# A change to a kernel

A Trainium2 kernel in Tile. Each change is traced through the code before it is run; then its result is given, and at the end why.

## The inputs

From the reference program:

~~~python
D_MODEL = 1024
BATCH = 1
SEQ = 256
DEPTH = 2
RMS_EPS = 1e-6
SSD_WIDTH = D_MODEL
SSD_HEAD_DIM = 64
SSD_HEADS = SSD_WIDTH // SSD_HEAD_DIM
SSD_GROUPS = 2
SSD_HEADS_PER_GROUP = SSD_HEADS // SSD_GROUPS
SSD_STATE = 64
SSD_CONV = 4
SSD_CHUNK = 128
SSD_CONV_DIM = SSD_WIDTH + 2 * SSD_GROUPS * SSD_STATE
GLA_HEADS = 8
GLA_VALUE_WIDTH = D_MODEL
GLA_KEY_WIDTH = D_MODEL // 2
GLA_HEAD_K = GLA_KEY_WIDTH // GLA_HEADS
GLA_HEAD_V = GLA_VALUE_WIDTH // GLA_HEADS
GLA_GATE_RANK = 16
GLA_GATE_NORMALIZER = 16.0
GLA_CHUNK = 64
EVEN_SPLITS = (SSD_WIDTH, SSD_CONV_DIM, SSD_HEADS, GLA_KEY_WIDTH, GLA_KEY_WIDTH, GLA_VALUE_WIDTH, GLA_GATE_RANK, GLA_VALUE_WIDTH)
EVEN_IN_WIDTH = sum(EVEN_SPLITS)
EVEN_MIX_WIDTH = SSD_WIDTH + GLA_VALUE_WIDTH
MOBA_HEADS = 16
MOBA_HEAD_DIM = 64
MOBA_WIDTH = MOBA_HEADS * MOBA_HEAD_DIM
MOBA_BLOCK = 256
MOBA_TOPK = 3
MOBA_Q_CHUNK = 32
ODD_IN_WIDTH = 4 * MOBA_WIDTH
N_EVEN = (DEPTH + 1) // 2
N_ODD = DEPTH // 2
def setup_inputs(seed: int = 0) -> dict:
    key = jax.random.key(seed)
    ks = jax.random.split(key, 20)
    nrm = jax.random.normal
    f32 = jnp.float32
    dt_init = jnp.exp(jax.random.uniform(ks[6], (N_EVEN, SSD_HEADS), f32, np.log(1e-3), np.log(1e-1)))
    return {
        'x': nrm(ks[0], (BATCH, SEQ, D_MODEL), f32),
        'even_norm': 1.0 + 0.02 * nrm(ks[1], (N_EVEN, D_MODEL), f32),
        'even_w_in': nrm(ks[2], (N_EVEN, D_MODEL, EVEN_IN_WIDTH), f32) * D_MODEL ** -0.5,
        'even_conv_w': nrm(ks[3], (N_EVEN, SSD_CONV, SSD_CONV_DIM), f32) * SSD_CONV ** -0.5,
        'even_conv_b': 0.02 * nrm(ks[4], (N_EVEN, SSD_CONV_DIM), f32),
        'even_a_log': jnp.log(jax.random.uniform(ks[5], (N_EVEN, SSD_HEADS), f32, 1.0, 16.0)),
        'even_dt_bias': dt_init + jnp.log(-jnp.expm1(-dt_init)),
        'even_d_skip': 1.0 + 0.1 * nrm(ks[7], (N_EVEN, SSD_HEADS), f32),
        'even_ssd_norm': 1.0 + 0.02 * nrm(ks[8], (N_EVEN, SSD_WIDTH), f32),
        'even_gate_w2': nrm(ks[9], (N_EVEN, GLA_GATE_RANK, GLA_KEY_WIDTH), f32) * GLA_GATE_RANK ** -0.5,
        'even_gate_b': 0.1 * nrm(ks[10], (N_EVEN, GLA_KEY_WIDTH), f32),
        'even_gla_norm': 1.0 + 0.02 * nrm(ks[11], (N_EVEN, GLA_HEAD_V), f32),
        'even_w_out': nrm(ks[12], (N_EVEN, EVEN_MIX_WIDTH, D_MODEL), f32) * EVEN_MIX_WIDTH ** -0.5,
        'odd_norm': 1.0 + 0.02 * nrm(ks[13], (N_ODD, D_MODEL), f32),
        'odd_w_in': nrm(ks[14], (N_ODD, D_MODEL, ODD_IN_WIDTH), f32) * D_MODEL ** -0.5,
        'odd_w_out': nrm(ks[15], (N_ODD, MOBA_WIDTH, D_MODEL), f32) * MOBA_WIDTH ** -0.5,
        'final_norm': 1.0 + 0.02 * nrm(ks[16], (D_MODEL,), f32),
    }
def setup_inputs(seed=0):
    import zlib
    import numpy as np
    out = dict(_drawn_inputs(seed))
    spreads = {}
    factors = {'even_conv_b': 4.038,
     'even_ssd_norm': 5.808,
     'even_gate_b': 3.917,
     'even_gla_norm': 7.981,
     'odd_norm': 8.0,
     'final_norm': 2.857}
    for name, (base, spread) in spreads.items():
        noise = np.random.default_rng([zlib.crc32(name.encode()), seed]).standard_normal(out[name].shape)
        drawn = base * np.exp(spread * noise) if base else spread * noise
        out[name] = jnp.asarray(drawn.astype(out[name].dtype))
    for name, factor in factors.items():
        out[name] = (out[name] * factor).astype(out[name].dtype)
    return out
~~~

## The kernel

This version passes the check below.

~~~python
import heapq
from contextlib import ExitStack
import numpy as np
import concourse.bass as bass
import concourse.tile as tile
from concourse import mybir
from concourse._compat import with_exitstack
F32 = mybir.dt.float32
F32R = mybir.dt.float32r
AF = mybir.ActivationFunctionType
ALU = mybir.AluOpType
AX = mybir.AxisListType
P = 128
T = 256
D = 1024
KB = D // P
EPS = 1e-6
NEG = -1e30
NW = 7
ORDER_B = (8, 9, 0, 10, 1, 11, 2, 12, 3, 13, 4, 14, 5, 15, 6, 16, 7, 17)
C_EN, C_SN, C_ON = 0, 8, 16
C_CW, C_CB, C_GB, C_DS, C_GN = 24, 64, 74, 78, 86
C_DTB, C_AL = 87, 103
C_N = 119
M_ID, M_TRI, M_MASK = 0, 128, 384
M_N = 768
@with_exitstack
def trunk(ctx, tc, xT_d, x_d, cst_d, mat_d, gw2_d, fn_d, wa_d, wb_d, wc_d, wv_d, wp_d, wf_d, out_d):
    nc = tc.nc
    V, S, G, TE = nc.vector, nc.scalar, nc.gpsimd, nc.tensor
    cpool = ctx.enter_context(tc.tile_pool(name="consts", bufs=1))
    wraw = ctx.enter_context(tc.tile_pool(name="wraw", bufs=4))
    whi = ctx.enter_context(tc.tile_pool(name="whi", bufs=NW))
    wlo = ctx.enter_context(tc.tile_pool(name="wlo", bufs=NW))
    big = ctx.enter_context(tc.tile_pool(name="big", bufs=1))
    tmp = ctx.enter_context(tc.tile_pool(name="tmp", bufs=2))
    sm = ctx.enter_context(tc.tile_pool(name="sm", bufs=2))
    psg = ctx.enter_context(tc.tile_pool(name="psg", bufs=4, space=bass.MemoryType.PSUM))
    psm = ctx.enter_context(tc.tile_pool(name="psm", bufs=4, space=bass.MemoryType.PSUM))
    ctx.enter_context(tc.manual_schedule(engines={mybir.EngineType.PE}))
    def pg(name):
        return psg.tile([P, 512], F32, name=name, tag="g")
    def pm(name):
        return psm.tile([P, 512], F32, name=name, tag="m")
    def fetch(src, kbs, cols, name):
        raw = wraw.tile([P, kbs, cols], F32, name="r_" + name, tag="raw")
        nc.sync.dma_start(raw, src)
        return raw
    def split(raw, kbs, cols, name):
        hi = whi.tile([P, kbs, cols], F32R, name="h_" + name, tag="hi")
        lo = wlo.tile([P, kbs, cols], F32R, name="l_" + name, tag="lo")
        S.activation(hi, raw, AF.Copy)
        V.tensor_sub(lo, raw, hi.bitcast(F32))
        return hi, lo
    pieces, index, got, raws = [], {}, [], []
    def plan(key, src, kbs, cols):
        index[key] = len(pieces)
        pieces.append((key, src, kbs, cols))
    def prefetch(end):
        for j in range(len(got), min(len(pieces), end)):
            k_, src, kbs, cols = pieces[j]
            name = "_".join(str(q_) for q_ in k_)
            if j >= len(raws):
                raws.append(fetch(src, kbs, cols, name))
            got.append(split(raws[j], kbs, cols, name))
    def need(key, oldest=None):
        i = index[key]
        prefetch(index[oldest or key] + NW)
        return got[i]
    def plan_tm(name, src):
        for q_ in range(4):
            plan((name, q_), src[:, 2 * q_:2 * q_ + 2, :], 2, src.shape[2])
    for k0, n_ in ((0, 1), (1, 1), (2, 2), (4, 2), (6, 2)):
        plan(("a0", k0), wa_d[0][:, k0:k0 + n_, :], n_, 416)
    for j in ORDER_B:
        plan(("b", j), wb_d[j], KB, P)
    for c in range(1, 5):
        plan_tm(f"a{c}", wa_d[c])
    for j in range(18, 26):
        plan(("b", j), wb_d[j], KB, P)
    for n in range(2):
        plan_tm(f"c1{n}", wc_d[n, 1])
    for n in range(2):
        plan_tm(f"c0{n}", wc_d[n, 0])
    for n in range(2):
        plan_tm(f"v{n}", wv_d[n])
    for j in range(24):
        plan(("p", j), wp_d[j], KB, P)
    for n in range(2):
        plan_tm(f"f{n}", wf_d[n])
    clock = {"now": 0.0, "seq": 0}
    waiting = []
    def spend(ns):
        clock["now"] += ns
    def spawn(gen, delay=0.0):
        clock["seq"] += 1
        heapq.heappush(waiting, (clock["now"] + delay, clock["seq"], gen))
    def step():
        _, _, gen = heapq.heappop(waiting)
        try:
            spawn(gen, next(gen))
        except StopIteration:
            pass
    def due():
        while waiting and waiting[0][0] <= clock["now"]:
            step()
    def drain():
        while waiting:
            clock["now"] = max(clock["now"], waiting[0][0])
            step()
    def mm(out, lhsT, rhs, start=True, stop=True):
        m, n = lhsT.shape[-1], 1
        for d_ in rhs.shape[1:]:
            n *= d_
        TE.matmul(out, lhsT, rhs, start=start, stop=stop)
        spend(max(m / 1.2, n / 2.4) if lhsT.dtype == F32R else 2 * max(m / 1.2, n / 1.2))
    def tr(out, in_):
        TE.transpose(out, in_, ident)
        spend(107)
    def mm3(ps, ahi, alo, bhi, blo, first, last):
        mm(ps, ahi, bhi, first, False)
        mm(ps, ahi, blo, False, False)
        mm(ps, alo, bhi, False, last)
        due()
    xT = big.tile([P, KB, T], F32, name="xT", tag="xT")
    cst = cpool.tile([P, C_N], F32, name="cst")
    mat = cpool.tile([P, M_N], F32, name="mat")
    gw2 = cpool.tile([16, 512], F32, name="gw2")
    nc.scalar.dma_start(cst, cst_d)
    j = 0
    for k0, n_ in ((0, 1), (1, 1), (2, 2), (4, 2), (6, 2)):
        nc.sync.dma_start(xT[:, k0:k0 + n_, :], xT_d[:, k0:k0 + n_, :])
        if j < 4:
            k_, src, kbs, cols = pieces[j]
            raws.append(fetch(src, kbs, cols, "_".join(str(q_) for q_ in k_)))
            j += 1
    ident = mat[:, M_ID:M_ID + P]
    tri = [mat[:, M_TRI + P * i:M_TRI + P * i + P] for i in range(2)]
    mask = mat[:, M_MASK:M_MASK + 3 * P]
    ones = cpool.tile([P, 1], F32, name="ones")
    mhalf = cpool.tile([P, 2], F32, name="mhalf")
    V.memset(ones, 1.0)
    V.memset(mhalf, -0.5)
    scanm = big.tile([P, 16, 64], F32, name="scanm", tag="s3")
    G.memset(scanm, 1.0)
    G.memset(scanm[:, :, 0:1], 0.0)
    hhi = big.tile([P, KB, T], F32R, name="hhi", tag="hhi")
    hlo = big.tile([P, KB, T], F32R, name="hlo", tag="hlo")
    xsq = big.tile([P, KB, T], F32, name="xsq", tag="y")
    for kb in range(KB):
        en = cst[:, C_EN + kb:C_EN + kb + 1]
        V.tensor_scalar(hhi[:, kb, :], xT[:, kb, :], en, None, op0=ALU.mult)
        V.scalar_tensor_tensor(hlo[:, kb, :], xT[:, kb, :], en, hhi[:, kb, :].bitcast(F32),
                               op0=ALU.mult, op1=ALU.subtract)
    prefetch(1)
    prefetch(2)
    for k4 in range(4):
        S.activation(xsq[:, 2 * k4:2 * k4 + 2, :], xT[:, 2 * k4:2 * k4 + 2, :], AF.Square)
    for w in (4, 2, 1):
        G.tensor_tensor(xsq[:, 0:w, :], xsq[:, 0:w, :], xsq[:, w:2 * w, :], op=ALU.add)
    def rms_from_sum(ss, n, width, name):
        v = sm.tile([P, n], F32, name=name + "_v", tag=name + "_v")
        r = sm.tile([P, n], F32, name=name, tag=name)
        V.tensor_scalar(v, ss, 1.0 / width, EPS, op0=ALU.mult, op1=ALU.add)
        G.tensor_tensor(r, v, mhalf[:, 0:n], op=ALU.pow)
        return r
    def colsum(sq, name):
        ps = pm(name)
        for tt in range(2):
            mm(ps[:, tt:tt + 1], sq[:, tt * P:tt * P + P], ones)
        return ps
    def row_bcast(cols, name):
        ps = pm(name)
        for tt, c in enumerate(cols):
            tr(ps[:, tt * P:tt * P + P], c.to_broadcast([P, P]))
        return ps
    rb = cpool.tile([P, T], F32, name="rb")
    rhalf = cpool.tile([P, 2], F32, name="rhalf")
    env = {}
    v = big.tile([P, 2, D], F32, name="v", tag="v")
    gs = big.tile([P, 2, D], F32, name="gs", tag="gs")
    dtr = sm.tile([P, 2, 16], F32, name="dtr", tag="dtr", bufs=1)
    glr = sm.tile([P, 2, 16], F32, name="glr", tag="glr", bufs=1)
    def tm_evac(c, tt, ps):
        r = env["rcol"][:, tt:tt + 1]
        lo, hi = c * 416 - 32, c * 416 + 416 - 32
        if c == 0:
            V.scalar_tensor_tensor(dtr[:, tt, :], ps[:, 0:16], r, cst[:, C_DTB:C_DTB + 16], op0=ALU.mult, op1=ALU.add)
            V.tensor_scalar(glr[:, tt, :], ps[:, 16:32], r, None, op0=ALU.mult)
        vlo, vhi = max(lo, 0), min(hi, D)
        if vhi > vlo:
            S.activation(v[:, tt, vlo:vhi], ps[:, vlo - lo:vhi - lo], AF.Copy, scale=r)
        glo, ghi = max(lo - D, 0), hi - D
        if ghi > glo:
            n = ghi - glo
            th = tmp.tile([P, 416], F32, name=f"gth{c}_{tt}", tag="t2")
            src = ps[:, glo + D - lo:ghi + D - lo]
            S.activation(th[:, 0:n], src, AF.Tanh, scale=rhalf[:, tt:tt + 1])
            V.scalar_tensor_tensor(gs[:, tt, glo:ghi], th[:, 0:n], 1.0, src, op0=ALU.add, op1=ALU.mult)
    def gemm_tm(name, hi8, lo8, cols, outs, cuts=((0, 2), (2, 2), (4, 2), (6, 2))):
        for q_, (k0, n_) in enumerate(cuts):
            hi, lo = need((name, k0 if name == "a0" else q_))
            for tt in range(2):
                for j in range(n_):
                    kb = k0 + j
                    mm3(outs[tt][:, 0:cols], hi8[:, kb, tt * P:tt * P + P], lo8[:, kb, tt * P:tt * P + P],
                        hi[:, j, :], lo[:, j, :], kb == 0, kb == KB - 1)
    def gemm_a(c):
        ps = [pg(f"pa{c}_{tt}") for tt in range(2)]
        cuts = ((0, 1), (1, 1), (2, 2), (4, 2), (6, 2)) if c == 0 else ((0, 2), (2, 2), (4, 2), (6, 2))
        gemm_tm(f"a{c}", hhi, hlo, 416, ps, cuts)
        return ps
    def gemm_fm(key, hi8, lo8, name):
        hi, lo = need(key)
        ps = pg(name)
        for kb in range(KB):
            mm3(ps[:, 0:T], hi[:, kb, :], lo[:, kb, :], hi8[:, kb, :], lo8[:, kb, :], kb == 0, kb == KB - 1)
        return ps[:, 0:T]
    def gemm_b(blk):
        return gemm_fm(("b", blk), hhi, hlo, f"pb{blk}")
    def st(name):
        return sm.tile([P, 2, 16], F32, name=name, tag=name, bufs=1)
    na, se, sd, s1, s2, sp, mx, dt, dta = (st(n) for n in ("na", "se", "sd", "s1", "s2", "sp", "mx", "dt", "dta"))
    cwh = cpool.tile([P, 50], F32, name="cwh")
    ea = cpool.tile([P, 16], F32, name="ea")
    acs = st("acs")
    nacs = st("nacs")
    glT = cpool.tile([16, T], F32, name="glT")
    gab = big.tile([P, 4, T], F32, name="gab", tag="s0")
    gmn = big.tile([P, 4, T], F32, name="gmn", tag="s1")
    gcs = big.tile([P, 16, 64], F32, name="gcs", tag="s2")
    flat = lambda a: a.rearrange("p a b -> p (a b)")
    def co_first(ps):
        env["rcol"] = rcol = rms_from_sum(colsum(xsq[:, 0, :], "ss1")[:, 0:2], 2, D, "rcol")
        V.tensor_scalar(rhalf, rcol, 0.5, None, op0=ALU.mult)
        V.tensor_scalar(cwh, cst[:, C_CW:C_CW + 50], 0.5, None, op0=ALU.mult)
        S.activation(ea, cst[:, C_AL:C_AL + 16], AF.Exp)
        for tt in range(2):
            tm_evac(0, tt, ps[tt])
        yield 1600
        S.activation(rb, row_bcast([rcol[:, tt:tt + 1] for tt in range(2)], "rbp")[:, 0:T], AF.Copy)
        env["rb"] = True
        V.scalar_tensor_tensor(na, dtr, -1.0, dtr, op0=ALU.mult, op1=ALU.min)
        S.activation(se, na, AF.Exp)
        V.tensor_scalar(sd, se, 2.0, None, op0=ALU.add)
        V.reciprocal(sd, sd)
        V.tensor_tensor(s1, se, sd, op=ALU.mult)
        V.tensor_tensor(s2, s1, s1, op=ALU.mult)
        V.tensor_scalar(sp, s2, 1.0 / 17, None, op0=ALU.mult)
        for q_ in (15, 13, 11, 9, 7, 5, 3):
            V.scalar_tensor_tensor(sp, sp, 1.0 / q_, s2, op0=ALU.add, op1=ALU.mult)
        V.scalar_tensor_tensor(sp, sp, 1.0, s1, op0=ALU.add, op1=ALU.mult)
        V.tensor_scalar(mx, dtr, 0.0, None, op0=ALU.max)
        V.scalar_tensor_tensor(dt, sp, 2.0, mx, op0=ALU.mult, op1=ALU.add)
        V.scalar_tensor_tensor(dta, dt, -1.0, ea[:, None, :].to_broadcast([P, 2, 16]), op0=ALU.mult, op1=ALU.mult)
        yield 1500
        gtp = pm("gtp")
        for tt in range(2):
            tr(gtp[0:16, tt * P:tt * P + P], glr[:, tt, :])
        V.tensor_copy(glT, gtp[0:16, 0:T])
        yield 4500
        acp = pm("acp")
        for tt in range(2):
            mm(acp[:, 16 * tt:16 * tt + 16], tri[tt], dta[:, tt, :])
        V.tensor_copy(acs, acp[:, 0:32].rearrange("p (a b) -> p a b", a=2))
        for b2 in range(2):
            lg = pm(f"lg{b2}")
            for j in range(2):
                b = 2 * b2 + j
                mm(lg[:, j * T:j * T + T], gw2[:, b * P:b * P + P], glT)
            for j in range(2):
                b = 2 * b2 + j
                gbc = cst[:, C_GB + b:C_GB + b + 1]
                S.activation(gab[:, b, :], lg[:, j * T:j * T + T], AF.Abs, bias=gbc)
                V.tensor_scalar(gmn[:, b, :], lg[:, j * T:j * T + T], gbc, 0.0, op0=ALU.add, op1=ALU.min)
            yield 2500
        S.activation(gab, gab, AF.Exp, scale=-1.0)
        S.activation(gab, gab, AF.Ln, bias=1.0)
        yield 3000
        V.tensor_sub(gmn, gmn, gab)
        V.tensor_tensor_scan(flat(gcs), flat(scanm), flat(gmn), 0.0, op0=ALU.mult, op1=ALU.add)
    xs = big.tile([P, KB, T], F32, name="xs", tag="xT")
    bc = big.tile([P, 2, T], F32, name="bc", tag="bc")
    pads = []
    for i in range(2):
        pd = cpool.tile([P, T + 4], F32, name=f"pad{i}")
        G.memset(pd[:, 0:4], 0.0)
        pads.append(pd)
    def conv_block(blk, ps):
        pd = pads[blk % 2]
        V.tensor_tensor(pd[:, 4:4 + T], ps, rb, op=ALU.mult)
        u = tmp.tile([P, T], F32, name=f"cu{blk}", tag="t1a")
        w = lambda i: cwh[:, 4 * blk + i:4 * blk + i + 1]
        S.activation(u, pd[:, 4:4 + T], AF.Identity, scale=w(3), bias=cwh[:, 40 + blk:41 + blk])
        for i in range(3):
            V.scalar_tensor_tensor(u, pd[:, 1 + i:1 + i + T], w(i), u, op0=ALU.mult, op1=ALU.add)
        th = tmp.tile([P, T], F32, name=f"cth{blk}", tag="t1b")
        S.activation(th, u, AF.Tanh)
        dst = xs[:, blk, :] if blk < 8 else bc[:, blk - 8, :]
        V.scalar_tensor_tensor(dst, th, 1.0, u, op0=ALU.add, op1=ALU.mult)
    cbT = []
    y = big.tile([P, KB, T], F32, name="y", tag="y")
    def co_cb():
        yield 4000
        for g in range(2):
            r = slice(64 * g, 64 * g + 64)
            ps = pm(f"cb{g}")
            mm(ps[:, 0:T], bc[r, 0, 0:P], bc[r, 1, :])
            mm(ps[:, T:T + P], bc[r, 0, P:T], bc[r, 1, P:T])
            sb = big.tile([P, 3 * P], F32, name=f"cbT{g}", tag=f"cbT{g}")
            S.activation(sb, ps[:, 0:3 * P], AF.Copy)
            cbT.append(sb)
    def co_pair(blk):
        yield 4000
        tp = pm(f"xtp{blk}")
        for tt in range(2):
            tr(tp[:, tt * P:tt * P + P], xs[:, blk, tt * P:tt * P + P])
        xdt = tmp.tile([P, 2, 2, 64], F32, name=f"xdt{blk}", tag="t1c")
        V.tensor_tensor(xdt, tp[:, 0:T].rearrange("p (a b c) -> p a b c", a=2, b=2),
                        dt[:, :, 2 * blk:2 * blk + 2][:, :, :, None].to_broadcast([P, 2, 2, 64]), op=ALU.mult)
        e = tmp.tile([P, 2, 3, P], F32, name=f"e{blk}", tag="t3")
        for j in range(2):
            h = 2 * blk + j
            ab = row_bcast([acs[:, tt, h:h + 1] for tt in range(2)], f"ab{h}")
            S.activation(e[:, j, 0:2, :].rearrange("p a b -> p (a b)"), ab[:, 0:T], AF.Relu, scale=-1.0,
                         bias=acs[:, 0, h:h + 1])
            S.activation(e[:, j, 2, :], ab[:, P:T], AF.Relu, scale=-1.0, bias=acs[:, 1, h:h + 1])
        ef = e.rearrange("p a b c -> p (a b c)")
        S.activation(ef, ef, AF.Exp, scale=-1.0)
        for j in range(2):
            G.affine_select(out=e[:, j, 0:3:2, :], in_=e[:, j, 0:3:2, :], pattern=[[0, 2], [1, P]],
                            compare_op=ALU.is_ge, fill=0.0, base=0, channel_multiplier=-1)
        V.tensor_tensor(e, e, cbT[blk // 4].rearrange("p (a b) -> p a b", a=3)[:, None, :, :].to_broadcast([P, 2, 3, P]),
                        op=ALU.mult)
        yield 7000
        yp = pm(f"yp{blk}")
        for j in range(2):
            r = slice(64 * j, 64 * j + 64)
            mm(yp[r, 0:T], xdt[:, 0, j, :], e[:, j, 0:2, :].rearrange("p a b -> p (a b)"), True, False)
            mm(yp[r, P:T], xdt[:, 1, j, :], e[:, j, 2, :], False, True)
        V.scalar_tensor_tensor(y[:, blk, :], xs[:, blk, :], cst[:, C_DS + blk:C_DS + blk + 1], yp[:, 0:T],
                               op0=ALU.mult, op1=ALU.add)
    q = big.tile([P, 4, T], F32, name="q", tag="obhi")
    k = big.tile([P, 4, T], F32, name="k", tag="oblo")
    f3 = lambda a: a.rearrange("p a (c d) -> p (a c) d", d=64)
    qf, kf = f3(q), f3(k)
    full = [P, 16, 64]
    def gla_decays():
        e1 = big.tile([P, 16, 64], F32, name="e1", tag="s0")
        e2 = big.tile([P, 16, 64], F32, name="e2", tag="s1")
        e3 = big.tile([P, 16, 64], F32, name="e3", tag="s3")
        e4 = big.tile([P, 16, 64], F32, name="e4", tag="s4")
        dl = cpool.tile([P, 4, 4], F32, name="dl")
        V.tensor_tensor(e2, gcs, gcs[:, :, 32:33].to_broadcast(full), op=ALU.subtract)
        V.tensor_tensor(e4, gcs[:, :, 63:64].to_broadcast(full), gcs, op=ALU.subtract)
        S.activation(e1, e2, AF.Exp, scale=1.0 / 16)
        S.activation(e2, e2, AF.Exp, scale=-1.0 / 16)
        S.activation(e3, gcs, AF.Exp, scale=1.0 / 16)
        S.activation(e4, e4, AF.Exp, scale=1.0 / 16)
        S.activation(dl.rearrange("p a b -> p (a b)"), gcs[:, :, 63], AF.Exp, scale=1.0 / 16)
        env["gla"] = (e1, e2, e3, e4, dl)
    def gla_qk():
        e1, e2, e3, e4, dl = env["gla"]
        V.scalar_tensor_tensor(e1, qf, 0.125, e1, op0=ALU.mult, op1=ALU.mult)
        V.scalar_tensor_tensor(e3, qf, 0.125, e3, op0=ALU.mult, op1=ALU.mult)
        V.tensor_tensor(e2, kf, e2, op=ALU.mult)
        V.tensor_tensor(e4, kf, e4, op=ALU.mult)
        qs = big.tile([P, 4, 2, 64], F32, name="qs", tag="qs")
        ks = big.tile([P, 4, 2, 64], F32, name="ks", tag="ks")
        e3v = e3.rearrange("p (a c) d -> p a c d", a=4)
        e4v = e4.rearrange("p (a c) d -> p a c d", a=4)
        G.tensor_copy(qs[:, :, 0, :], e3v[:, :, 2, :])
        V.tensor_tensor(qs[:, :, 1, :], e3v[:, :, 3, :], dl[:, :, 2:3].to_broadcast([P, 4, 64]), op=ALU.mult)
        V.tensor_tensor(ks[:, :, 0, :], e4v[:, :, 0, :], dl[:, :, 1:2].to_broadcast([P, 4, 64]), op=ALU.mult)
        G.tensor_copy(ks[:, :, 1, :], e4v[:, :, 1, :])
        env["qs"], env["ks"] = qs, ks
    def co_gla_head(h):
        e1, e2, e3, e4, dl = env["gla"]
        qs, ks = env["qs"], env["ks"]
        b, r = h // 2, slice(64 * (h % 2), 64 * (h % 2) + 64)
        sp_ = pm(f"gs{h}")
        blkv = lambda a, c0, n: a[r, 4 * b + c0:4 * b + c0 + n, :].rearrange("p a b -> p (a b)")
        mm(sp_[:, 0:P], blkv(e2, 0, 2), blkv(e1, 0, 2))
        mm(sp_[:, P:2 * P], ks[r, b, :, :].rearrange("p a b -> p (a b)"), qs[r, b, :, :].rearrange("p a b -> p (a b)"))
        mm(sp_[:, 2 * P:3 * P], blkv(e2, 2, 2), blkv(e1, 2, 2))
        for i in range(2):
            mm(sp_[0:64, 384 + 64 * i:448 + 64 * i], e4[r, 4 * b + 2 * i, :], e3[r, 4 * b + 2 * i + 1, :])
        sT = tmp.tile([P, 3, P], F32, name=f"sT{h}", tag="t1d")
        S.activation(sT.rearrange("p a b -> p (a b)"), sp_[:, 0:3 * P], AF.Copy)
        G.affine_select(out=sT[:, 0:3:2, :], in_=sT[:, 0:3:2, :], pattern=[[0, 2], [1, P]],
                        compare_op=ALU.is_ge, fill=0.0, base=0, channel_multiplier=-1)
        V.tensor_copy(sT[0:64, 0:3:2, 64:P], sp_[0:64, 384:512].rearrange("p (a b) -> p a b", a=2))
        yield 3500
        op = pm(f"go{h}")
        vc = slice(P * h, P * h + P)
        mm(op[:, 0:P], sT[:, 0, :], v[:, 0, vc])
        mm(op[:, P:T], sT[:, 1, :], v[:, 0, vc], True, False)
        mm(op[:, P:T], sT[:, 2, :], v[:, 1, vc], False, True)
        sq = tmp.tile([P, T], F32, name=f"osq{h}", tag="t1e")
        ss = sm.tile([P, 2], F32, name=f"oss{h}", tag="oss")
        for tt in range(2):
            S.activation(sq[:, tt * P:tt * P + P], op[:, tt * P:tt * P + P], AF.Square, accum_out=ss[:, tt:tt + 1])
        rr = rms_from_sum(ss, 2, P, f"rr{h % 2}")
        V.tensor_tensor(rr, rr, rhalf, op=ALU.mult)
        ob = tmp.tile([P, T], F32, name=f"ob{h}", tag="t1f")
        for tt in range(2):
            V.scalar_tensor_tensor(ob[:, tt * P:tt * P + P], op[:, tt * P:tt * P + P], rr[:, tt:tt + 1],
                                   gs[:, tt, vc], op0=ALU.mult, op1=ALU.mult)
        yield 4500
        tp = pm(f"obt{h}")
        for tt in range(2):
            tr(tp[:, tt * P:tt * P + P], ob[:, tt * P:tt * P + P])
        obhi, oblo = env["ob"]
        gn = cst[:, C_GN:C_GN + 1]
        S.activation(obhi[:, h, :], tp[:, 0:T], AF.Copy, scale=gn)
        V.scalar_tensor_tensor(oblo[:, h, :], tp[:, 0:T], gn, obhi[:, h, :].bitcast(F32),
                               op0=ALU.mult, op1=ALU.subtract)
    def co_gla(heads):
        for h in heads:
            spawn(co_gla_head(h))
            yield 3400
    ps = gemm_a(0)
    nc.sync.dma_start(mat, mat_d)
    nc.sync.dma_start(gw2, gw2_d)
    spawn(co_first(ps))
    due()
    for blk in ORDER_B:
        ps = gemm_b(blk)
        if blk < 10:
            conv_block(blk, ps)
            if blk < 8:
                spawn(co_pair(blk))
            elif blk == 9:
                spawn(co_cb())
        else:
            V.tensor_tensor((q if blk < 14 else k)[:, (blk - 10) % 4, :], ps, rb, op=ALU.mult)
            if blk == 16:
                gla_decays()
    gla_qk()
    env["ob"] = (big.tile([P, KB, T], F32R, name="obhi", tag="obhi"), big.tile([P, KB, T], F32R, name="oblo", tag="oblo"))
    for c in range(1, 5):
        ps = gemm_a(c)
        for tt in range(2):
            tm_evac(c, tt, ps[tt])
        hs = {2: (0,), 3: (1, 2, 3), 4: (4, 5, 6, 7)}.get(c, ())
        spawn(co_gla(hs), 800)
    x1 = big.tile([P, 2, D], F32, name="x1", tag="xT")
    nc.scalar.dma_start(x1, x_d)
    ylate = {}
    acc = cpool.tile([P, T], F32, name="yacc")
    def gate_block(b, ps):
        u = tmp.tile([P, T], F32, name=f"zu{b}", tag="t1a")
        V.scalar_tensor_tensor(u, ps, 0.5, rb, op0=ALU.mult, op1=ALU.mult)
        th = tmp.tile([P, T], F32, name=f"zth{b}", tag="t1b")
        S.activation(th, u, AF.Tanh)
        V.scalar_tensor_tensor(th, th, 1.0, u, op0=ALU.add, op1=ALU.mult)
        V.tensor_tensor(y[:, b, :], y[:, b, :], th, op=ALU.mult)
        sq = tmp.tile([P, T], F32, name=f"ysq{b}", tag="t1g")
        S.activation(sq, y[:, b, :], AF.Square)
        if b == 0:
            G.tensor_copy(acc, sq)
        else:
            G.tensor_tensor(acc, acc, sq, op=ALU.add)
    for b in range(KB):
        gate_block(b, gemm_b(18 + b))
    drain()
    obhi, oblo = env["ob"]
    yhi = big.tile([P, KB, T], F32R, name="yhi", tag="v")
    ylo = big.tile([P, KB, T], F32R, name="ylo", tag="gs")
    for b in range(KB):
        sn = cst[:, C_SN + b:C_SN + b + 1]
        S.activation(yhi[:, b, :], y[:, b, :], AF.Copy, scale=sn)
        V.scalar_tensor_tensor(ylo[:, b, :], y[:, b, :], sn, yhi[:, b, :].bitcast(F32),
                               op0=ALU.mult, op1=ALU.subtract)
    def co_r2():
        yield 5000
        env["r2"] = rms_from_sum(colsum(acc, "ss2")[:, 0:2], 2, D, "r2")
    spawn(co_r2())
    for n in range(2):
        ps = [pg(f"pc1_{n}_{tt}") for tt in range(2)]
        gemm_tm(f"c1{n}", obhi, oblo, 512, ps)
        cs = slice(512 * n, 512 * n + 512)
        for tt in range(2):
            V.tensor_tensor(x1[:, tt, cs], x1[:, tt, cs], ps[tt], op=ALU.add)
    def part(ps, name, hi8, lo8, tt, kbs, oldest=None):
        for kb in kbs:
            hi, lo = need((name, kb // 2), oldest)
            mm3(ps, hi8[:, kb, tt * P:tt * P + P], lo8[:, kb, tt * P:tt * P + P], hi[:, kb % 2, :], lo[:, kb % 2, :],
                kb == 0, kb == KB - 1)
    def gemm_tt(name, hi8, lo8, tag):
        for tt in range(2):
            ps = pg(f"{tag}{tt}")
            part(ps, name, hi8, lo8, tt, range(KB), (name, 0) if tt == 0 else None)
            yield tt, ps
    ssn = sm.tile([P, 2, 2], F32, name="ssn", tag="ssn", bufs=1)
    h1hi = big.tile([P, KB, T], F32R, name="h1hi", tag="hhi")
    h1lo = big.tile([P, KB, T], F32R, name="h1lo", tag="hlo")
    def co_norm(tt):
        s = sm.tile([P, 1], F32, name=f"sn{tt}", tag="sn")
        V.tensor_tensor(s, ssn[:, tt, 0:1], ssn[:, tt, 1:2], op=ALU.add)
        r = rms_from_sum(s, 1, D, f"rn{tt}")
        hn = big.tile([P, D], F32, name=f"hn{tt}", tag=f"s{tt}")
        V.tensor_scalar(hn, x1[:, tt, :], r, None, op0=ALU.mult)
        yield 3600
        for g in range(2):
            tp = pm(f"htp{tt}{g}")
            for j in range(4):
                tr(tp[:, j * P:j * P + P], hn[:, (4 * g + j) * P:(4 * g + j) * P + P])
            for j in range(4):
                kb = 4 * g + j
                on = cst[:, C_ON + kb:C_ON + kb + 1]
                S.activation(h1hi[:, kb, tt * P:tt * P + P], tp[:, j * P:j * P + P], AF.Copy, scale=on)
                V.scalar_tensor_tensor(h1lo[:, kb, tt * P:tt * P + P], tp[:, j * P:j * P + P], on,
                                       h1hi[:, kb, tt * P:tt * P + P].bitcast(F32), op0=ALU.mult, op1=ALU.subtract)
    for n in range(2):
        cs = slice(512 * n, 512 * n + 512)
        for tt, ps in gemm_tt(f"c0{n}", yhi, ylo, f"pc0{n}"):
            r2 = env["r2"]
            V.scalar_tensor_tensor(x1[:, tt, cs], ps, r2[:, tt:tt + 1], x1[:, tt, cs], op0=ALU.mult, op1=ALU.add)
            jk = tmp.tile([P, 512], F32, name=f"j{n}{tt}", tag="t2")
            S.activation(jk, x1[:, tt, cs], AF.Square, accum_out=ssn[:, tt, n:n + 1])
            if n == 1:
                spawn(co_norm(tt))
                due()
    va = big.tile([P, 2, D], F32, name="va", tag="y")
    for n in range(2):
        for tt, ps in gemm_tt(f"v{n}", h1hi, h1lo, f"pv{n}"):
            if n == 0 and tt == 0:
                drain()
            S.activation(va[:, tt, 512 * n:512 * n + 512], ps, AF.Copy)
    oghi = big.tile([P, KB, T], F32R, name="oghi", tag="obhi")
    oglo = big.tile([P, KB, T], F32R, name="oglo", tag="oblo")
    def co_attn(pr, qt, kt, ops, j, delay):
        yield delay
        h = 2 * pr + j
        r = slice(64 * j, 64 * j + 64)
        sp_ = pm(f"as{h}")
        mm(sp_[:, 0:P], qt[r, 0:P], kt[r, 0:P])
        mm(sp_[:, P:3 * P], qt[r, P:T], kt[r, :])
        pt = tmp.tile([P, 3 * P], F32, name=f"pt{h}", tag="t1d")
        nm = sm.tile([P, 2], F32, name=f"nm{h}", tag="nm")
        sme = sm.tile([P, 2], F32, name=f"sme{h}", tag="sme")
        halves = ((0, slice(0, P)), (1, slice(P, 3 * P)))
        for tt, cs in halves:
            V.tensor_tensor_reduce(out=pt[:, cs], in0=sp_[:, cs], in1=mask[:, cs], scale=-0.125, scalar=3e38,
                                   op0=ALU.add, op1=ALU.min, accum_out=nm[:, tt:tt + 1])
            S.activation(pt[:, cs], pt[:, cs], AF.Exp, scale=-1.0, bias=nm[:, tt:tt + 1], accum_out=sme[:, tt:tt + 1])
        V.reciprocal(sme, sme)
        for tt, cs in halves:
            V.tensor_scalar(pt[:, cs], pt[:, cs], sme[:, tt:tt + 1], None, op0=ALU.mult)
        yield 3300
        tp = pm(f"ptp{h}")
        for i in range(3):
            tr(tp[:, i * P:i * P + P], pt[:, i * P:i * P + P])
        pT = tmp.tile([P, 3 * P], F32, name=f"pT{h}", tag="t3")
        S.activation(pT, tp[:, 0:3 * P], AF.Copy)
        yield 1300
        hc = slice(64 * h, 64 * h + 64)
        mm(ops[r, 0:T], va[:, 0, hc], pT[:, 0:T], True, False)
        mm(ops[r, P:T], va[:, 1, hc], pT[:, T:3 * P], False, True)
        env[("o", h)] = True
    def co_gate(pr, ops, delay):
        yield delay
        while ("o", 2 * pr) not in env or ("o", 2 * pr + 1) not in env or ("z", pr) not in env:
            yield 300
        og = tmp.tile([P, T], F32, name=f"og{pr}", tag="t1f")
        V.scalar_tensor_tensor(og, ops[:, 0:T], 0.5, env[("z", pr)], op0=ALU.mult, op1=ALU.mult)
        S.activation(oghi[:, pr, :], og, AF.Copy)
        V.tensor_sub(oglo[:, pr, :], og, oghi[:, pr, :].bitcast(F32))
        env[("og", pr)] = True
    for pr in range(8):
        qk = []
        for i in range(2):
            ps = gemm_fm(("p", 3 * pr + i), h1hi, h1lo, f"pp{pr}_{i}")
            t_ = tmp.tile([P, T], F32, name=f"qk{pr}_{i}", tag=("t1a", "t1c")[i])
            S.activation(t_, ps, AF.Copy)
            qk.append(t_)
        ops = pm(f"ao{pr}")
        for j in range(2):
            spawn(co_attn(pr, *qk, ops, j, 700 + 1000 * j))
        spawn(co_gate(pr, ops, 6000))
        ps = gemm_fm(("p", 3 * pr + 2), h1hi, h1lo, f"pp{pr}_2")
        th = tmp.tile([P, T], F32, name=f"mth{pr}", tag="t1b")
        S.activation(th, ps, AF.Tanh, scale=0.5)
        zs = tmp.tile([P, T], F32, name=f"zs{pr}", tag="t1e")
        V.scalar_tensor_tensor(zs, th, 1.0, ps, op0=ALU.add, op1=ALU.mult)
        env[("z", pr)] = zs
    fnb = big.tile([P, D], F32, name="fnb", tag="s2")
    nc.scalar.dma_start(fnb, fn_d.to_broadcast([P, D]))
    ssf = sm.tile([P, 2, 2], F32, name="ssf", tag="ssf", bufs=1)
    def add_res(n, tt, ps):
        cs = slice(512 * n, 512 * n + 512)
        V.tensor_tensor(x1[:, tt, cs], x1[:, tt, cs], ps, op=ALU.add)
        jk = tmp.tile([P, 512], F32, name=f"jf{n}{tt}", tag="t2")
        S.activation(jk, x1[:, tt, cs], AF.Square, accum_out=ssf[:, tt, n:n + 1])
    def finish(tt):
        s = sm.tile([P, 1], F32, name=f"sf{tt}", tag="sn")
        V.tensor_tensor(s, ssf[:, tt, 0:1], ssf[:, tt, 1:2], op=ALU.add)
        r = rms_from_sum(s, 1, D, f"rf{tt}")
        for n in range(2):
            cs = slice(512 * n, 512 * n + 512)
            o = tmp.tile([P, 512], F32, name=f"o{tt}{n}", tag="t2")
            V.scalar_tensor_tensor(o, x1[:, tt, cs], r, fnb[:, cs], op0=ALU.mult, op1=ALU.mult)
            nc.sync.dma_start(out_d[tt * P:tt * P + P, cs], o)
    pf = {(n, tt): pg(f"pf{n}_{tt}") for n in range(2) for tt in range(2)}
    lead = range(KB - 1)
    part(pf[0, 0], "f0", oghi, oglo, 0, lead, ("f0", 0))
    part(pf[0, 1], "f0", oghi, oglo, 1, lead)
    part(pf[1, 0], "f1", oghi, oglo, 0, lead, ("f0", 3))
    drain()
    for n in range(2):
        part(pf[n, 0], f"f{n}", oghi, oglo, 0, (KB - 1,), ("f0", 3))
        add_res(n, 0, pf[n, 0])
    part(pf[0, 1], "f0", oghi, oglo, 1, (KB - 1,), ("f0", 3))
    add_res(0, 1, pf[0, 1])
    finish(0)
    part(pf[1, 1], "f1", oghi, oglo, 1, range(KB))
    add_res(1, 1, pf[1, 1])
    finish(1)
def _pack(inp):
    f = np.float32
    a = {n: np.asarray(v) for n, v in inp.items()}
    kp = lambda w: np.ascontiguousarray(w.reshape(-1, P, w.shape[-1]).transpose(1, 0, 2))
    col = lambda w: w.reshape(-1, P).T
    x = a["x"][0]
    wi = a["even_w_in"][0]
    z, xbc, dtw, qw, kw, vw, gl, gw = np.split(wi, np.cumsum([1024, 1280, 16, 512, 512, 1024, 16]), axis=1)
    tile_cols = lambda w, c: np.ascontiguousarray(kp(w).reshape(P, KB, -1, c).transpose(2, 0, 1, 3))
    def tile_kc(w):
        m = w.reshape(-1, KB, P, 2, 512).transpose(3, 0, 2, 1, 4)
        return np.ascontiguousarray(m)
    cst = np.zeros((P, C_N), f)
    cst[:, C_EN:C_EN + 8] = col(a["even_norm"][0])
    cst[:, C_SN:C_SN + 8] = col(a["even_ssd_norm"][0])
    cst[:, C_ON:C_ON + 8] = col(a["odd_norm"][0])
    cst[:, C_CW:C_CW + 40] = a["even_conv_w"][0].reshape(4, 10, P).transpose(2, 1, 0).reshape(P, 40)
    cst[:, C_CB:C_CB + 10] = col(a["even_conv_b"][0])
    cst[:, C_GB:C_GB + 4] = col(a["even_gate_b"][0])
    cst[:, C_DS:C_DS + 8] = col(np.repeat(a["even_d_skip"][0], 64))
    cst[:, C_GN] = a["even_gla_norm"][0]
    cst[:, C_DTB:C_DTB + 16] = a["even_dt_bias"][0][None, :]
    cst[:, C_AL:C_AL + 16] = a["even_a_log"][0][None, :]
    i = np.arange(P)
    mat = np.zeros((P, M_N), f)
    mat[:, M_ID:M_ID + P] = np.eye(P, dtype=f)
    mat[:, M_TRI:M_TRI + P] = -(i[:, None] > i[None, :]).astype(f)
    mat[:, M_TRI + P:M_TRI + 2 * P] = (i[:, None] <= i[None, :]).astype(f)
    low = np.where(i[None, :] <= i[:, None], 0.0, NEG).astype(f)
    mat[:, M_MASK:M_MASK + P] = low
    mat[:, M_MASK + 2 * P:M_MASK + 3 * P] = low
    wo = a["odd_w_in"][0]
    qo, ko, vo, zo = (wo[:, 1024 * j:1024 * j + 1024] for j in range(4))
    pair = np.concatenate([w.reshape(D, 8, 1, P) for w in (qo, ko, zo)], axis=2).reshape(D, 8 * 384)
    return {
        "xT": kp(np.ascontiguousarray(x.T)),
        "x": np.ascontiguousarray(x.reshape(2, P, D).transpose(1, 0, 2)),
        "cst": cst,
        "mat": mat,
        "gw2": np.ascontiguousarray(a["even_gate_w2"][0]),
        "fn": a["final_norm"].reshape(1, D),
        "wa": tile_cols(np.concatenate([dtw, gl, vw, gw], axis=1), 416),
        "wb": tile_cols(np.concatenate([xbc, qw, kw, z], axis=1), P),
        "wc": tile_kc(a["even_w_out"][0]),
        "wv": tile_kc(vo)[:, 0],
        "wp": tile_cols(pair, P),
        "wf": tile_kc(a["odd_w_out"][0])[:, 0],
    }
_ORDER = ["xT", "x", "cst", "mat", "gw2", "fn", "wa", "wb", "wc", "wv", "wp", "wf"]
def kernel(**inputs):
    import concourse.bacc as bacc
    from concourse.bass_utils import run_bass_kernel_spmd
    arrays = {"in_" + n: v for n, v in _pack(inputs).items()}
    nc = bacc.Bacc("TRN2", target_bir_lowering=False, num_devices=1)
    args = [nc.dram_tensor("in_" + n, arrays["in_" + n].shape, F32, kind="ExternalInput").ap() for n in _ORDER]
    args.append(nc.dram_tensor("out", (T, D), F32, kind="ExternalOutput").ap())
    with tile.TileContext(nc) as tc:
        trunk(tc, *args)
    r = run_bass_kernel_spmd(nc, [arrays], core_ids=[0])
    return r.results[0]["out"].reshape(1, T, D)
~~~

## The check

Each version is built for the chip and then run in the instruction-level simulator with its race detector on. The run must end, and the outputs must be finite and agree with the reference within bounds. A version can fail by a data race, a semaphore race, a deadlock, NaN or inf, wrong values, a read of memory that it has not written, or a refusal by the build. The simulator fills memory that was never written with NaN and refuses most reads of bytes that still belong to an earlier tile. Tile gives a tile its slot at its first write; tiles of one tag take their slots in the order in which the code first writes them, while other ready work may be reordered; a deadlock over slots is found when the kernel is built.

## Change 1, to the kernel above

~~~diff
--- before.py
+++ after.py
@@ -237,7 +237,7 @@
         S.activation(ea, cst[:, C_AL:C_AL + 16], AF.Exp)
         for tt in range(2):
             tm_evac(0, tt, ps[tt])
-        yield 1600
+        yield 3600
         S.activation(rb, row_bcast([rcol[:, tt:tt + 1] for tt in range(2)], "rbp")[:, 0:T], AF.Copy)
         env["rb"] = True
         V.scalar_tensor_tensor(na, dtr, -1.0, dtr, op0=ALU.mult, op1=ALU.min)
@@ -258,7 +258,7 @@
         for tt in range(2):
             tr(gtp[0:16, tt * P:tt * P + P], glr[:, tt, :])
         V.tensor_copy(glT, gtp[0:16, 0:T])
-        yield 4500
+        yield 7000
         acp = pm("acp")
         for tt in range(2):
             mm(acp[:, 16 * tt:16 * tt + 16], tri[tt], dta[:, tt, :])
@@ -286,7 +286,9 @@
         pd = cpool.tile([P, T + 4], F32, name=f"pad{i}")
         G.memset(pd[:, 0:4], 0.0)
         pads.append(pd)
-    def conv_block(blk, ps):
+    def co_conv(blk, ps):
+        while "rb" not in env:
+            yield 100
         pd = pads[blk % 2]
         V.tensor_tensor(pd[:, 4:4 + T], ps, rb, op=ALU.mult)
         u = tmp.tile([P, T], F32, name=f"cu{blk}", tag="t1a")
@@ -298,10 +300,14 @@
         S.activation(th, u, AF.Tanh)
         dst = xs[:, blk, :] if blk < 8 else bc[:, blk - 8, :]
         V.scalar_tensor_tensor(dst, th, 1.0, u, op0=ALU.add, op1=ALU.mult)
+        if blk < 8:
+            spawn(co_pair(blk))
+        elif blk == 9:
+            spawn(co_cb())
     cbT = []
     y = big.tile([P, KB, T], F32, name="y", tag="y")
     def co_cb():
-        yield 4000
+        yield 8000
         for g in range(2):
             r = slice(64 * g, 64 * g + 64)
             ps = pm(f"cb{g}")
@@ -311,7 +317,7 @@
             S.activation(sb, ps[:, 0:3 * P], AF.Copy)
             cbT.append(sb)
     def co_pair(blk):
-        yield 4000
+        yield 9000
         tp = pm(f"xtp{blk}")
         for tt in range(2):
             tr(tp[:, tt * P:tt * P + P], xs[:, blk, tt * P:tt * P + P])
@@ -427,11 +433,8 @@
     for blk in ORDER_B:
         ps = gemm_b(blk)
         if blk < 10:
-            conv_block(blk, ps)
-            if blk < 8:
-                spawn(co_pair(blk))
-            elif blk == 9:
-                spawn(co_cb())
+            spawn(co_conv(blk, ps))
+            due()
         else:
             V.tensor_tensor((q if blk < 14 else k)[:, (blk - 10) % 4, :], ps, rb, op=ALU.mult)
             if blk == 16:
@@ -473,7 +476,7 @@
         V.scalar_tensor_tensor(ylo[:, b, :], y[:, b, :], sn, yhi[:, b, :].bitcast(F32),
                                op0=ALU.mult, op1=ALU.subtract)
     def co_r2():
-        yield 5000
+        yield 10000
         env["r2"] = rms_from_sum(colsum(acc, "ss2")[:, 0:2], 2, D, "r2")
     spawn(co_r2())
     for n in range(2):
~~~

### Trace

1. Hunks in the diff's order:
   - `co_first`: `yield 1600` becomes 3600, so the PE transposes for `rb` (pool `psm`, tag "m") move later.
   - `co_first`: `yield 4500` becomes 7000, so `acp`, `acs`, the `lg` tiles and the `gcs` scan move later.
   - `conv_block` becomes the generator `co_conv`, which polls `env` for "rb". It touches `pads`, tags "t1a" and "t1b", `xs`, `bc`, and holds a "g" PSUM tile.
   - `co_conv` gains the spawns of `co_pair` and `co_cb`.
   - `co_cb` yields 8000 and `co_pair` yields 9000 (`cbT`, `acs`, `dt`, `xs`, tags "t1c" and "t3").
   - The block loop calls `spawn(co_conv(blk, ps))` and then `due()`.
   - `co_r2` yields 10000 (`acc`, `env["r2"]`).
   No shape, tag or buffer count changes.

2. The clock. A split matmul of `gemm_b` has m=128 and n=256, so it spends max(106.7, 106.7) = 106.7 ns. One block has 24 of them, about 2560 ns. `colsum` spends 2 x 213 = 427 ns. Let 0 be the time just after the first segment of `co_first`. That generator then resumes near 3600, and block 8 ends at 2560.

3. Does the poll hold a PSUM tile too long? The PE runs in written order, so a fifth "g" tile written before the transposes of `rb` could close a cycle.
   - "g" order: pa0_0, pa0_1, pb8, pb9, pb0.
   - At 2560 `co_conv(8)` is spawned and `due()` runs it. "rb" is absent, so it goes to 2660, and `due` stops because that exceeds now.
   - In block 9 (2560 to 5120) each `mm3` calls `due()`. At the first one past 3600, `co_first` issues `row_bcast` and sets `env["rb"] = True`. The next poll of `co_conv(8)` comes at most 100 ns of clock later, still inside block 9.
   - The transposes therefore precede pb0 on the PE. When they issue, the "g" tiles in use are pa0_0, pa0_1, pb8 and pb9, exactly four, each with its own slot. pb0 takes the slot of pa0_0, whose readers in `tm_evac` depend only on `colsum`, earlier on the PE.
   No cycle forms.

4. Are `rcol`, `ident` and `rb` written before they are read? `rcol` is made in the first segment. `ident` comes from `nc.sync.dma_start(mat, mat_d)`, written ahead of `spawn(co_first(ps))`. Readers of `rb`: `gate_block` comes after the block loop, and `co_conv` is guarded by the key, set on the line after the activation that writes the tile. The unguarded read in the `else` branch first happens at block 10, the fourth block, near 10240. The activation is traced near 3600.

5. Can the generator run twice at once, or spin for ever? `step` pops a generator before `next(gen)`, and `mm` and `tr` do not call `due`. A poll reschedules at now+100, above now, so each `due` ends. From block 9 on the key exists when `co_conv` starts, so it runs to its end inside the `due()` that follows the block.

6. Conv order and pads. `co_conv(8)` uses pad 0 in block 9, `co_conv(9)` pad 1 after it, `co_conv(0)` pad 0. The last, blk 7, uses pad 1. "t1a" and "t1b" are taken in the same order as traced, and each pair is consumed within one step, so two buffers suffice. Nested names such as `co_pair` exist by call time.

7. `co_cb` reads `bc[r, 0, :]` and `bc[r, 1, :]`. It is spawned only after `co_conv(9)`, and `co_conv(8)` finished in block 9. It resumes near 5120+8000 = 13120 and appends both `cbT` entries without a yield.
   `co_pair(0)` is spawned near 7680 and resumes near 16680. `cbT[0]` exists by then. Later pairs only come later, and the heap serves times in order.

8. Does the postponed `acs` still precede `co_pair`? `co_first`: 3600, +1500 = 5100, +7000 = 12100 plus the few hundred ns spent. There `V.tensor_copy(acs, ...)` is traced; 12100 against 16680 leaves over 4 us. `dt` is traced in the segment at 3600. A late step of `co_first` delays only its own chain, but `mm3` calls `due()` each time, so it is late by little more than one `mm3`, small against that margin.

9. `gcs`: `lg0` at 12100, `lg1` at 14600, `Exp`/`Ln` at 17100, scan at 20100. `gla_decays` runs after blk 16, the sixteenth block, at 40960 or later. The scan is the last reader of `scanm` (tag "s3") and `gmn` ("s1"), so e1, e2 and e3 take slots whose earlier tiles have no later access.

10. "t3" and "t1c" have two buffers, held across `yield 7000`. Pairs arrive every two blocks, at least 5120 ns apart. Pair n+2 first writes `e` at least 10240 ns after pair n, whose `yp` matmuls come at 7000. At most two are alive. No pair's PE work waits on a slot that a later PE instruction frees.

11. Does a delayed `co_pair(7)` read `xs` after `x1` takes tag "xT"? `co_conv(7)` runs after the seventeenth block, near 43520. Its two stages come near 52520 and 59520. The block loop ends at 46080 and each `gemm_a` spends 48 x 173 = 8320, four of them 33280, so `nc.scalar.dma_start(x1, x_d)` is written near 79360. Extra spends push both. The final reads of `xs` and writes of `y` come about 20 us earlier, hence also before `gate_block(0)` reads `y`.

12. `co_r2` first steps in the first `mm3` of c10 and resumes near 10600. The c1 products take 2 x 48 x 213 = 20480, and c0 reads `env["r2"]` after 5120 more. The key is present, and `acc` was finished by the gate blocks' writes traced earlier.

13. "m" PSUM: every postponed tile (`rbp`, `gtp`, `acp`, `lg`, `cb`, `xtp`, `ab`, `yp`, `ss2`) is filled and read out inside one step, so four slots rotate without one being held across a yield. The moved Vector and Scalar operations have the same operands as before, and Tile issues their waits, bank dependencies included.

14. Weighing: the arithmetic is untouched; only trace positions move. The riskiest access is the read of `rb` and pb8 in the polled `co_conv(8)`. It is closed by `while "rb" not in env` together with the resume at 3600, inside block 9 and before the fifth "g" tile. Next is `x1` over `xs`, with some 20 us of clock to spare. No fault remains, and the forecast is that the version passes.

Verdict before the run: it passes the check (chance of passing: 93 in 100).

### Result

The version passed the check.

## Why change 1 passed

A near version read memory that it had not written, or went out of bounds:

~~~text
RuntimeError: Attempt to read data for sbuf tensor rb_143 (id: 24) accessed memory that's uninitialized
~~~

From that version to this one:

~~~diff
--- before.py
+++ after.py
@@ -287,5 +287,7 @@
         G.memset(pd[:, 0:4], 0.0)
         pads.append(pd)
-    def conv_block(blk, ps):
+    def co_conv(blk, ps):
+        while "rb" not in env:
+            yield 100
         pd = pads[blk % 2]
         V.tensor_tensor(pd[:, 4:4 + T], ps, rb, op=ALU.mult)
@@ -299,4 +301,8 @@
         dst = xs[:, blk, :] if blk < 8 else bc[:, blk - 8, :]
         V.scalar_tensor_tensor(dst, th, 1.0, u, op0=ALU.add, op1=ALU.mult)
+        if blk < 8:
+            spawn(co_pair(blk))
+        elif blk == 9:
+            spawn(co_cb())
     cbT = []
     y = big.tile([P, KB, T], F32, name="y", tag="y")
@@ -428,9 +434,6 @@
         ps = gemm_b(blk)
         if blk < 10:
-            conv_block(blk, ps)
-            if blk < 8:
-                spawn(co_pair(blk))
-            elif blk == 9:
-                spawn(co_cb())
+            spawn(co_conv(blk, ps))
+            due()
         else:
             V.tensor_tensor((q if blk < 14 else k)[:, (blk - 10) % 4, :], ps, rb, op=ALU.mult)
~~~

The riskiest place is the first read of `rb`, in the conv of block 8. The change moves `S.activation(rb, ...)` behind `yield 3600`. One `gemm_b` block spends 24 x 106.7, about 2560 ns, so block 8 ends before `co_first` resumes. Python then reaches `V.tensor_tensor(pd[:, 4:4 + T], ps, rb, op=ALU.mult)` with no write of `rb` yet traced. A read traced first gets no dependency on a later write, so Tile cannot order it behind that write.

The near version calls `conv_block(blk, ps)` straight after `gemm_b(blk)`, with no guard. Its message names the outcome: `rb_143` "accessed memory that's uninitialized". That the reader was block 8's conv is likely; the message names no instruction.

Here `while "rb" not in env:` holds the conv back. `mm3` calls `due()`, so `co_first` resumes inside block 9, writes `rb` and sets the key, and the conv follows. The fourth "g" tile is then current, so pb8 can wait without starving the PE. The unguarded `else` read begins at block 10, near 10240 ns. In the kernel before the change, `yield 1600` put the write inside block 8.

The deciding rule, that the write must be traced before the read, comes from the code and the message.

The trace in hindsight. Steps 2 to 4 decided it: 2560 ns for block 8 against a resume at 3600, the guard on "rb", and the unguarded `else` read only near 10240. Recounted: 427 for `colsum`, 12100 for `acs` against 16680 for `co_pair(0)`, 8320 per later `gemm_a`, and 79360 against 59520 for the "xT" slot all hold. The pass agrees with the closed doubts on the four "g" slots, `cbT`, `xs` and `env["r2"]` in the simulator; a chip was not run.

To carry over. When a delay in a generator-driven schedule moves a tile's first write, compare its resume time on the cost clock with the first traced read of that tile, and check that each reader is either guarded by a flag set after the write or traced later.
